# A change to a kernel

A Trainium2 kernel in raw Bass. Each change is traced through the code before it is run; then its result is given, and at the end why.

## The inputs

From the reference program:

~~~python
D_MODEL = 1024
BATCH = 1
SEQ = 1024
DEPTH = 1
DEC_BATCH = 8
DEC_SEQ = 1
PAST_LEN = 8192
PAGE_SIZE = 128
GDN_HEAD_DIM = 128
GDN_WIDTH = D_MODEL // 2
GDN_HEADS = GDN_WIDTH // GDN_HEAD_DIM
GDN_CHUNK = 64
CONV_WIDTH = 4
S5_CH_PER_GROUP = 16
S5_WIDTH = D_MODEL - GDN_WIDTH
S5_GROUPS = S5_WIDTH // S5_CH_PER_GROUP
S5_STATE = 64
MIX_WIDTH = GDN_WIDTH + S5_WIDTH
QKV_WIDTH = 3 * GDN_WIDTH
IN_COLS = QKV_WIDTH + GDN_WIDTH + 2 * GDN_HEADS + S5_WIDTH
N_EXPERTS = 16
N_EXPERT_GROUPS = 4
EXPERTS_PER_GROUP = N_EXPERTS // N_EXPERT_GROUPS
TOP_K = 2
D_EXPERT = 256
NORM_EPS = 1e-6
kernel_name = 'hymba_gdn_s5_grouped_moe_step'
~~~

The reference program's inputs, by name, type and shape:

~~~text
x_prompt: float32 [1, 1024, 1024]
x_sample: float32 [8, 1, 1024]
c_prompt: float32 [1, 1024]
c_sample: float32 [8, 1024]
state_conv: float32 [1, 8, 3, 1536]
state_gdn: float32 [1, 8, 4, 128, 128]
state_s5_re: float32 [1, 8, 32, 64]
state_s5_im: float32 [1, 8, 32, 64]
norm1_g: float32 [1, 1024]
norm2_g: float32 [1, 1024]
w_ada: float32 [1, 1024, 6144]
b_ada: float32 [1, 6144]
w_in: float32 [1, 1024, 2568]
conv_w: float32 [1, 4, 1536]
a_log: float32 [1, 4]
dt_bias: float32 [1, 4]
gdn_norm_g: float32 [1, 128]
s5_lambda_re: float32 [1, 32, 64]
s5_lambda_im: float32 [1, 32, 64]
s5_log_dt: float32 [1, 32]
s5_b_re: float32 [1, 32, 64, 16]
s5_b_im: float32 [1, 32, 64, 16]
s5_c_re: float32 [1, 32, 16, 64]
s5_c_im: float32 [1, 32, 16, 64]
s5_d: float32 [1, 512]
s5_glu_w: float32 [1, 512, 512]
s5_glu_b: float32 [1, 512]
s5_norm_g: float32 [1, 512]
w_out: float32 [1, 1024, 1024]
w_router: float32 [1024, 16]
b_router: float32 [16]
w_gate: float32 [1, 16, 1024, 256]
w_up: float32 [1, 16, 1024, 256]
w_down: float32 [1, 16, 256, 1024]
final_g: float32 [1024]
~~~

## The kernel

This version passes the check below. Parts that the changes do not touch are left out, as marked.

~~~python
from contextlib import ExitStack
import concourse.bass as bass
from concourse import mybir
ALU = mybir.AluOpType
ACT = mybir.ActivationFunctionType
AX = mybir.AxisListType
F32 = mybir.dt.float32
I32 = mybir.dt.int32
U32 = mybir.dt.uint32
P = 128
D = 1024
KD = D // P
SEQ = 1024
NT = SEQ // P
DEC = 8
T = SEQ + DEC
HEADS = 4
GW = 512
QKV = 3 * GW
MQ = QKV // P
# ... lines 21 to 24 left out
LAGS = 8
NCH = SEQ // LAGS
# ... lines 27 to 29 left out
SEG = T // 3
# ... lines 31 to 34 left out
    def did(self, ins, name=None):
        ins.then_inc(self.sem, 1)
        self.n += 1
        if name is not None:
            self.at[name] = self.n
    def wait(self, eng, name):
        eng.wait_ge(self.sem, self.at.get(name, 1))
    def drain(self, eng):
        if self.n:
            eng.wait_ge(self.sem, self.n)
def emit(nc, A, O, marks):
    ctx = ExitStack()
    def sem(name):
        return ctx.enter_context(nc.semaphore(name))
# ... lines 49 to 52 left out
    with ctx:
        sb = lambda name, shape, dt=F32: ctx.enter_context(nc.sbuf_tensor(name, shape, dt))
        ps = [ctx.enter_context(nc.psum_tensor(f"bank{i}", [P, 512], F32)) for i in range(8)]
        ident = sb("ident", [P, P])
        vecT = sb("vecT", [P, 117])
        modT = sb("modT", [P, 48, 9])
        hT = sb("hT", [P, KD, T])
        tail = sb("tail", [P, MQ, 3 + DEC])
        small = sb("small", [P, 64])
        cT = sb("cT", [P, KD, 9])
# ... lines 63 to 65 left out
        def room(flat):
            at = [0]
            def part(rows, *shape):
# ... lines 69 to 76 left out
                elif len(shape) == 3:
                    v = v.rearrange("p (a b c) -> p a b c", b=shape[1], c=shape[2])
                return v
            return part
        mid = ctx.enter_context(ExitStack())
        msb = lambda name, shape, dt=F32: mid.enter_context(nc.sbuf_tensor(name, shape, dt))
        V = msb("V", [P, GROUPS, LAGS, CH])
        Vd = msb("Vd", [DEC, GW])
# ... lines 85 to 89 left out
        Q1, Q2 = s5_room(P, 4, P), s5_room(P, 4, P)
        X0 = s5_room(P, GROUPS, DEC)
        J = s5_room(P, P)
        LC = s5_room(P, 2, GROUPS, LAGS + 1)
        LB = s5_room(P, 2, GROUPS, LAGS)
        rho, ph = s5_room(P, GROUPS), s5_room(P, 2, GROUPS)
        s5 = {n: A["s5_" + n][0] for n in ("lambda_re", "lambda_im", "log_dt", "b_re", "b_im", "c_re", "c_im", "d")}
        ROUND = 12582912.0
        mid2 = ctx.enter_context(ExitStack())
        msb = lambda name, shape, dt=F32: mid2.enter_context(nc.sbuf_tensor(name, shape, dt))
        ZO = msb("ZO", [P, 18, GW])
        Z, Og = ZO[:, 0:9, :], ZO[:, 9:18, :]
        X = ZO[:, :, :].rearrange("p i n -> p (i n)").rearrange("p (i d) -> p i d", d=D)
        gates = msb("gates", [P, 9, 8])
        qkvT = msb("qkvT", [P, MQ, T])
        upper = msb("upper", [P, P])
        neg_lo = msb("neg_lo", [P, P])
        big_up = msb("big_up", [P, P])
        bd = msb("bd", [P, 4, P])
# ... lines 109 to 115 stand in the diff
        newrows = crows[0:11, :]
        scratch = room(Og[:, :, :].rearrange("p i n -> p (i n)"))
        lamrow = scratch(GROUPS, 2, P)
        drow = scratch(GROUPS, CH)
        lr, li, dtl = (scratch(P, GROUPS) for _ in range(3))
        B1, wt = scratch(P, GROUPS, CH), scratch(P, GROUPS, CH)
# ... lines 122 to 128 stand in the diff
        w_cols = [0, 512, 1024, QKV, QKV + GW + 8]
        w_land, w_first = [sem("w_in_a"), sem("w_in_b")], sem("w_first")
        cland, vland = sem("c_land"), sem("vec_land")
        x_land = [sem(f"x_land{n}") for n in range(4)]
        ada_land = [[sem(f"ada_land{h}_{n}") for n in range(4)] for h in range(2)]
        XG = ((0, 1), (2, 3), (4, 5), (6, 7, 8))
        early = room(w_ring[:, 1].rearrange("p k n -> p (k n)"))
        crow, sq, vrow = early(9, D), early(P, D), early(117, P)
        ada_row, cP = early(P, 2, 512), early(P, KD, 32)
        A1 = Q1.rearrange("p q n -> p (q n)")[:, 0:72].rearrange("p (k n) -> p k n", k=KD)
        pickq = Q2.rearrange("p q n -> p (q n)")[:, 0:18].rearrange("p (n b) -> p n b", n=2)
        qflat = qkvT[:, :, :].rearrange("p m t -> p (m t)")
        vflat = V[:, :, :, :].rearrange("p g j c -> p (g j c)")
        w_ada = A["w_ada"][0].rearrange("(k p) n -> p k n", p=P)
        def ada_in(h, k):
            flat, at = (qflat, k) if h == 0 else (vflat, k) if k < 4 else (qflat, k + 4)
            return flat[:, at * D:(at + 1) * D].rearrange("p (n c) -> p n c", n=2)
        rows = [(A["b_ada"][0], 48), (A["norm1_g"][0], 8), (A["norm2_g"][0], 8),
                (A["conv_w"][0].rearrange("i n -> (i n)"), 48), (A["gdn_norm_g"][0], 1),
                (A["s5_norm_g"][0], 4)]
        gate_land, conv_land, conv_out = sem("gate_land"), sem("conv_land"), sem("conv_out")
        pe, act, dve, pool = steps("s2_pe"), steps("s2_act"), steps("s2_dve"), steps("s2_pool")
        with nc.Block() as block:
            @block.sync
            def _(sp):
                def load_ada(h):
                    for k in range(KD):
                        src = w_ada[:, k, 0:2 * D].rearrange("p (n h c) -> p h n c", n=2, h=2)[:, h]
                        sp.dma_start(ada_in(h, k), src).then_inc(ada_land[h][k // 2], 16)
                sp.dma_start(crow[0:1, :], A["c_prompt"]).then_inc(cland, 16)
                sp.dma_start(crow[1:9, :], A["c_sample"]).then_inc(cland, 16)
                for n, tiles in enumerate(XG):
                    for i in tiles:
                        if i < NT:
                            sp.dma_start(X[:, i, :], A["x_prompt"][0, i * P:(i + 1) * P, :]).then_inc(x_land[n], 16)
                        else:
                            sp.dma_start(X[0:DEC, NT, :], A["x_sample"].rearrange("b o d -> (b o) d")).then_inc(x_land[n], 16)
                load_ada(0)
                sp.dma_start(w_ring[:, 0, :, 0:256], w_in_v[:, :, 0:256]).then_inc(w_first, 16)
                load_ada(1)
# ... lines 169 to 175 stand in the diff
                dve.wait(sp, "hT1")
                for n, name in enumerate(("lambda_re", "lambda_im")):
                    for rep in range(2):
                        sp.dma_start(lamrow[:, n, rep * ST:(rep + 1) * ST], s5[name]).then_inc(s5_land, 16)
                sp.dma_start(dtl[:, :], s5["log_dt"].unsqueeze(0).to_broadcast([P, GROUPS])).then_inc(s5_land, 16)
                sp.dma_start(drow[:, :], s5["d"].rearrange("(g c) -> g c", c=CH)).then_inc(s5_land, 16)
                b_re, b_im = (s5[n].rearrange("g p c -> p g c") for n in ("b_re", "b_im"))
                for dst, src in ((B1[0:ST], b_re), (B1[ST:P], b_im), (B2[0:ST], b_im), (B2[ST:P], b_re)):
                    sp.dma_start(dst, src).then_inc(s5_land, 16)
                c_re, c_im = (s5[n].rearrange("(q g) c p -> (g c) q p", q=4) for n in ("c_re", "c_im"))
                for dst, src in ((crow1[:, :, 0:ST], c_re), (crow1[:, :, ST:P], c_im), (crow2[:, :, 0:ST], c_im), (crow2[:, :, ST:P], c_re)):
                    sp.dma_start(dst, src).then_inc(s5_c, 16)
                for n, name in enumerate(("state_s5_re", "state_s5_im")):
                    sp.dma_start(x0row[:, :, n * ST:(n + 1) * ST], A[name][0].rearrange("(x b) g p -> (b g) x p", x=2)).then_inc(s5_x0, 16)
                dve.wait(sp, "newrows")
                sp.dma_start(O["conv_p"][0, 0], newrows[0:3, :]).then_inc(conv_out, 16)
                sp.dma_start(O["conv_s"][0, :, 2, :], newrows[3:11, :]).then_inc(conv_out, 16)
                sp.dma_start(O["conv_s"][0, :, 0:2, :], A["state_conv"][0, :, 1:3, :]).then_inc(conv_out, 16)
                sp.wait_ge(conv_out, 48)
            @block.tensor
            def _(t):
# ... lines 197 to 199 left out
                for k in range(KD):
# ... lines 201 to 214 left out
                def ada(h):
# ... lines 216 to 220 left out
                    for k in range(KD):
                        if k % 2 == 0:
                            t.wait_ge(ada_land[h][k // 2], 32)
                        for n in range(2):
                            j = 32 * (2 * n + k % 2)
                            mm = t.matmul(ps[6][j:j + 32, :], cP[:, k, :], ada_in(h, k)[:, n, :], start=(k < 2), stop=(k >= KD - 2))
# ... lines 227 to 242 left out
                def qkv(m, s, ks):
                    q = m // 4
                    for k in ks:
                        mm = t.matmul(ps[3 * (m % 2) + s][:, 0:SEG], w_ring[:, q % 2, k, (m % 4) * P:(m % 4 + 1) * P],
                                      hT[:, k, s * SEG:(s + 1) * SEG], start=(k == 0), stop=(k == KD - 1))
                    return mm
                def modulated(h):
                    dve.wait(t, f"hT{h}")
                    act.wait(t, f"hT{h}")
                lo, hi = range(4), range(4, KD)
# ... lines 253 to 267 left out
                    for s in range(3):
                        mm = qkv(m, s, hi)
                    pe.did(mm, f"qkv{m}")
                    if m == 0:
                        dve.wait(t, "A1_1")
                        conv_state()
                for m in range(2, MQ):
                    q = m // 4
                    if m == 2:
                        t.wait_ge(w_land[0], 16)
                    elif m % 4 == 0:
                        t.wait_ge(w_land[q % 2], 16 * (q // 2 + 1))
                    act.wait(t, f"pre{m - 2}")
                    for s in range(3):
                        mm = qkv(m, s, range(KD))
                    pe.did(mm, f"qkv{m}")
                    if m % 4 == 3:
                        pe.at[f"chunk{q}"] = pe.n
                t.wait_ge(gate_land, 16)
# ... lines 287 to 293 stand in the diff
                t.wait_ge(s5_land, 16 * 10)
                t.transpose(ps[7][:, 0:GROUPS], lamrow[:, 0, :], ident[0:GROUPS, 0:GROUPS])
                t.transpose(ps[7][:, GROUPS:2 * GROUPS], lamrow[:, 1, :], ident[0:GROUPS, 0:GROUPS])
                pe.did(t.transpose(ps[7][0:CH, 64:96], drow[:, :], ident[0:GROUPS, 0:GROUPS]), "lam")
                t.wait_ge(s5_x0, 32)
                for n in range(2):
                    mm = t.transpose(ps[4][:, n * P:(n + 1) * P], x0row[:, n, :], ident[:, :])
                pe.did(mm, "x0")
                dve.wait(t, "gate_rows")
                for step in range(2):
                    q = 3 + step
                    t.wait_ge(w_land[q % 2], 16 * (q // 2 + 1))
                    for i in range(9):
                        n = P if i < NT else DEC
# ... lines 308 to 322 stand in the diff
                            dve.wait(t, "lam")
                            for q4 in range(4):
# ... lines 325 to 333 stand in the diff
                for m in range(MQ):
                    dst = ps[4 + m // 4]
                    mm = t.transpose(dst[0:11, (m % 4) * P:(m % 4 + 1) * P], tail[:, m, :], ident[:, :])
                pe.did(mm, "newrows")
            @block.scalar
            def _(a):
                at = 0
                for v, n in rows:
                    a.dma_start(vrow[at:at + n, :], v.rearrange("(m p) -> m p", p=P)).then_inc(vland, 16)
                    at += n
                a.wait_ge(cland, 32)
                act.did(a.activation(crow[:, :], crow[:, :], ACT.Silu), "silu_c")
                dve.wait(a, "clear_ss")
                def squares(i):
                    n = P if i < NT else DEC
                    a.wait_ge(x_land[min(i // 2, 3)], 32 if i < 6 else 48)
                    act.drain(a)
                    act.did(a.activation(sq[0:n, :], X[0:n, i, :], ACT.Square, accum_out=small[0:n, i:i + 1]), f"ss{i}")
                def root(part, name):
                    dve.wait(a, "ms" + name)
                    act.did(a.activation(small[:, part], small[:, part], ACT.Sqrt), "rms" + name)
                def evict(i):
                    n = P if i < NT else DEC
                    pe.wait(a, f"xT0_{i}")
                    act.did(a.activation(hT[:, 0:4, i * P:i * P + n], ps[i % 3][:, :].rearrange("p (k n) -> p k n", k=4)[:, :, 0:n], ACT.Copy), f"ev0_{i}")
# ... lines 359 to 368 left out
                for h in range(2):
# ... lines 370 to 374 left out
                    for k in (4 * h + 1, 4 * h + 3):
                        act.did(a.activation(hT[:, k, 0:SEQ], hT[:, k, 0:SEQ], ACT.Identity, scale=A1[:, k, 0:1], bias=modT[:, k, 0:1]), f"hT{h}")
                for m in range(MQ):
# ... lines 378 to 382 left out
                    for s in range(3):
                        act.did(a.activation(pre[:, m % 2, 3 + s * SEG:3 + (s + 1) * SEG],
                                             ps[3 * (m % 2) + s][:, 0:SEG], ACT.Copy), f"pre{m}")
                    if m >= 1:
                        dve.wait(a, f"conv{m - 1}")
                        act.did(a.activation(qkvT[:, m - 1, :], qkvT[:, m - 1, :], ACT.Silu))
                dve.wait(a, f"conv{MQ - 1}")
                act.did(a.activation(qkvT[:, MQ - 1, :], qkvT[:, MQ - 1, :], ACT.Silu))
                a.wait_ge(s5_land, 16 * 10)
                act.did(a.activation(dtl[:, :], dtl[:, :], ACT.Exp), "dt")
                for b in range(18):
                    if b == 2:
                        dve.wait(a, "xre")
                        act.did(a.activation(w4[:, 2], w4[:, 0], ACT.Exp), "r1")
                        act.did(a.activation(rho[:, :], w4[:, 0], ACT.Exp, scale=float(LAGS)))
                        dve.wait(a, "red")
                        act.did(a.activation(w4[:, 3], w4[:, 1], ACT.Sin))
                        act.did(a.activation(w4[:, 4], w4[:, 1], ACT.Sin, scale=0.5), "sin")
                    elif b == 3:
                        pe.wait(a, "Q")
                        act.did(a.activation(Q1[:, :, :].rearrange("p q n -> p (q n)"), ps[5][:, :], ACT.Copy))
                        act.did(a.activation(Q2[:, :, :].rearrange("p q n -> p (q n)"), ps[7][:, :], ACT.Copy), "Q")
                        pe.wait(a, "x0")
# ... lines 406 to 411 stand in the diff
                    elif i < NT:
                        act.did(a.activation(V[:, :, i, :], ps[b % 4][:, :].rearrange("p (g c) -> p g c", c=CH), ACT.Copy), f"zu{b}")
                    else:
                        act.did(a.activation(Vd[:, :], ps[b % 4][0:n, :], ACT.Copy), f"zu{b}")
            @block.gpsimd
            def _(g):
                pool.did(g.memset(ident[:, :], 0.0))
                pool.did(g.memset(cP, 0.0), "cT0")
                pool.drain(g)
                pool.did(g.affine_select(out=ident[:, :], in_=ident[:, :], compare_op=ALU.not_equal, fill=1.0,
                                         base=0, pattern=[[-1, P]], channel_multiplier=1), "ident")
# ... lines 423 to 428 stand in the diff
                pool.did(g.memset(Z[:, NT, :], 0.0), "pad")
                pool.did(g.memset(J[:, :], 0.0))
                pool.did(g.memset(LC[:, 0, :, 0:1], 1.0))
                pool.did(g.memset(LC[:, 1, :, 0:1], 0.0))
                pool.drain(g)
                pool.did(g.affine_select(out=J[:, :], in_=J[:, :], compare_op=ALU.not_equal, fill=-1.0, base=-ST,
                                         pattern=[[-1, P]], channel_multiplier=1))
                pool.drain(g)
                pool.did(g.affine_select(out=J[:, :], in_=J[:, :], compare_op=ALU.not_equal, fill=1.0, base=ST,
                                         pattern=[[-1, P]], channel_multiplier=1), "clear")
                pool.did(g.memset(pick[:, :, :], 0.0))
# ... lines 440 to 445 stand in the diff
                pool.did(g.memset(bd[:, :, :], 1.0))
                pool.drain(g)
                pool.did(g.affine_select(out=upper[:, :], in_=upper[:, :], compare_op=ALU.is_ge, fill=0.0,
                                         base=0, pattern=[[1, P]], channel_multiplier=-1))
                pool.did(g.affine_select(out=neg_lo[:, :], in_=neg_lo[:, :], compare_op=ALU.is_ge, fill=-BIG,
                                         base=0, pattern=[[1, P]], channel_multiplier=-1))
                pool.did(g.affine_select(out=big_up[:, :], in_=big_up[:, :], compare_op=ALU.is_ge, fill=0.0,
                                         base=0, pattern=[[1, P]], channel_multiplier=-1))
                for j, b in enumerate((16, 32, 64)):
                    blocks = bd[:, j, :].rearrange("p (n b) -> p n b", b=b)
                    pool.drain(g)
                    pool.did(g.affine_select(out=blocks, in_=blocks, compare_op=ALU.is_ge, fill=0.0,
                                             base=0, pattern=[[-b, P // b], [0, b]], channel_multiplier=1))
                    pool.drain(g)
                    pool.did(g.affine_select(out=blocks, in_=blocks, compare_op=ALU.is_ge, fill=0.0,
                                             base=b - 1, pattern=[[b, P // b], [0, b]], channel_multiplier=-1))
                for j in (3, 2, 1):
                    pool.drain(g)
                    pool.did(g.tensor_tensor(bd[:, j, :], bd[:, j, :], bd[:, j - 1, :], ALU.subtract))
            @block.vector
            def _(v):
# ... lines 467 to 469 left out
                turned = ps[7][:, 0:72].rearrange("p (k n) -> p k n", k=KD)
# ... lines 471 to 482 left out
                def evict(i):
                    n = P if i < NT else DEC
                    pe.wait(v, f"xT1_{i}")
                    dve.did(v.tensor_copy(hT[:, 4:KD, i * P:i * P + n], ps[3 + i % 3][:, :].rearrange("p (k n) -> p k n", k=4)[:, :, 0:n]), f"ev1_{i}")
# ... lines 487 to 498 left out
                def modulation(h):
# ... lines 500 to 513 left out
                    for k in (4 * h, 4 * h + 2):
                        dve.did(v.tensor_scalar(hT[:, k, 0:SEQ], hT[:, k, 0:SEQ], A1[:, k, 0:1], modT[:, k, 0:1], ALU.mult, ALU.add))
                    dve.did(v.tensor_tensor(hT[:, ks, SEQ:T], hT[:, ks, SEQ:T], A1[:, ks, 1:9], ALU.mult))
                    dve.drain(v)
                    dve.did(v.tensor_tensor(hT[:, ks, SEQ:T], hT[:, ks, SEQ:T], modT[:, ks, 1:9], ALU.add), f"hT{h}")
                modulation(0)
                modulation(1)
                pe.wait(v, "conv_state")
                dve.did(v.tensor_copy(convd[:, :, :, :].rearrange("p m i b -> p m b i"),
                                      ps[7][:, 0:24 * MQ].rearrange("p (m b i) -> p m b i", m=MQ, i=3)), "conv_state")
                dve.drain(v)
                for m in range(MQ):
                    act.wait(v, f"pre{m}")
                    w = [vecT[:, CONVW + i * MQ + m:CONVW + i * MQ + m + 1] for i in range(CW)]
                    y, yd = qkvT[:, m, 0:SEQ], qkvT[:, m, SEQ:T]
                    dve.did(v.tensor_copy(tail[:, m, :], pre[:, m % 2, SEQ:3 + T]))
                    dve.did(v.tensor_scalar(yd, convd[:, m, 0, :], w[0], None, ALU.mult))
                    dve.did(v.tensor_scalar(y, pre[:, m % 2, 0:SEQ], w[0], None, ALU.mult))
                    for i in range(1, CW):
                        dve.drain(v)
                        old = convd[:, m, i, :] if i < 3 else pre[:, m % 2, 3 + SEQ:3 + T]
                        dve.did(v.scalar_tensor_tensor(out=yd, in0=old, scalar=w[i], in1=yd, op0=ALU.mult, op1=ALU.add))
                        dve.did(v.scalar_tensor_tensor(out=y, in0=pre[:, m % 2, i:i + SEQ], scalar=w[i], in1=y,
# ... lines 537 to 543 stand in the diff
                        dve.drain(v)
                    dve.did(v.tensor_tensor(out, x, y, op), name)
                def ts(out, x, c1, c2, op1, op2, name=None):
                    dve.drain(v)
                    dve.did(v.tensor_scalar(out, x, c1, c2, op1, op2) if c2 is not None else v.tensor_scalar(out, x, c1, None, op1), name)
                v.wait_ge(s5_land, 16 * 10)
                v.wait_ge(s5_c, 64)
                dve.did(v.tensor_scalar(crow1[:, :, ST:P], crow1[:, :, ST:P], -1.0, None, ALU.mult))
                dve.did(v.tensor_scalar(crow2[:, :, :], crow2[:, :, :], -1.0, None, ALU.mult), "crow")
                dve.did(v.tensor_scalar(B2[0:ST], B2[0:ST], -1.0, None, ALU.mult))
                pe.wait(v, "lam")
                dve.did(v.tensor_copy(lr[:, :], ps[7][:, 0:GROUPS]))
                dve.did(v.tensor_copy(li[:, :], ps[7][:, GROUPS:2 * GROUPS]))
                dve.did(v.tensor_copy(D16[:, :], ps[7][0:CH, 64:96]), "lam")
                act.wait(v, "dt")
                tt(w(0), lr[:, :], dtl[:, :], ALU.mult, "xre")
                tt(w(1), li[:, :], dtl[:, :], ALU.mult)
                ts(w(5), w(1), 1.0 / PI2, ROUND, ALU.mult, ALU.add)
                ts(w(5), w(5), ROUND, None, ALU.subtract, None)
# ... lines 563 to 594 left out
                for k in range(2, LAGS + 1):
# ... lines 596 to 603 left out
                for k in range(LAGS):
                    dve.did(v.tensor_copy(LB[:, :, :, k], LC[:, :, :, LAGS - 1 - k]))
# ... lines 606 to 620 left out
        s2.close()
        s3 = ctx.enter_context(ExitStack())
        t3 = lambda name, shape: s3.enter_context(nc.sbuf_tensor(name, shape, F32))
# ... lines 624 to 630 left out
        sqT = t3("sqT", [P, T])
# ... lines 632 to 640 left out
        Y, vb, kTn, at, qg, kd = (hT[:, :, :].rearrange("p k t -> p (k t)")[:, n * 1024:(n + 1) * 1024]
# ... lines 642 to 644 left out
        S = t3("S", [P, HEADS, P])
        zland = sem("zland")
        SLOTS = 2 * T // P + EXPERTS
        REGION = -(-T // P)
        BLOCKS = EXPERTS * REGION + 4
        h2_d = dram("h2_d", (T, D))
        ids_d = dram("ids_d", (BLOCKS * P, 1), I32)
        ys_d = dram("ys_d", ((SLOTS + 4) * P, D))
        ids_zero, ids_clear = s3.enter_context(nc.sbuf_tensor("ids_zero", [P, BLOCKS], I32)), sem("ids_clear")
# ... lines 654 to 657 left out
        with nc.Block() as block:
# ... lines 659 to 673 left out
            def _(g):
# ... lines 675 to 679 left out
                for c in range(NT):
# ... lines 681 to 694 left out
                    for k in range(1, 4):
                        for l in range(2):
                            if k > 1:
                                pe.wait(g, f"Z{k - 1}_{c}_{l}")
                            elif c > 0:
# ... lines 700 to 702 left out
            def _(t):
                for m in range(2 * HEADS):
                    (dve if m % 2 else act).wait(t, f"sq{m}")
                    for x in range(3):
                        mm = t.matmul(ps[2 + x][0:8, 0:SEG], pick[:, m, :], hT[:, m, x * SEG:(x + 1) * SEG], start=(m == 0), stop=(m == 2 * HEADS - 1))
# ... lines 708 to 717 left out
                def scan_step(c, l, step):
                    b = c % 2
                    bank = ps[6 + l]
                    for hh in range(2):
                        h = 2 * l + hh
                        lo, hi = bank[:, hh * P:(hh + 1) * P], bank[:, 256 + hh * P:256 + (hh + 1) * P]
                        if step == 0:
# ... lines 725 to 728 left out
                        elif step == 1:
# ... lines 730 to 739 left out
                    pe.did(mm, f"{('ks', 'u', 'o')[step]}{c}_{l}")
                def scan(c, step):
                    if c >= 0:
                        for l in range(2):
                            scan_step(c, l, step)
# ... lines 745 to 831 left out
                for step in range(3):
                    if step == 0:
                        for l in range(2):
                            dve.wait(t, f"Y3_{NT - 1}_{l}")
                    scan(NT - 1, step)
            @block.scalar
            def _(a):
                for m in range(0, 2 * HEADS, 2):
                    act.did(a.activation(hT[:, m, :], qkvT[:, m, :], ACT.Square), f"sq{m}")
# ... lines 841 to 851 left out
                for x in range(3):
                    act.did(a.activation(sqT[0:8, x * SEG:(x + 1) * SEG], ps[2 + x][0:8, 0:SEG], ACT.Copy), "ss_rows")
# ... lines 854 to 858 left out
                def scan_u(c):
                    if c >= 0:
                        for l in range(2):
                            pe.wait(a, f"u{c}_{l}")
                            act.did(a.activation(u[:, l].rearrange("p h n -> p (h n)"), ps[6 + l][:, 256:512], ACT.Copy), f"u{c}_{l}")
                def flat(x):
                    return x.rearrange("p h n -> p (h n)")
                for c in range(NT):
# ... lines 867 to 875 left out
                    for l in range(2):
                        pe.wait(a, f"kTn{c}_{l}")
                        act.did(a.activation(flat(kTn[:, b, l]), ps[3 * l + 2][:, 0:256], ACT.Copy), f"kTn{c}_{l}")
                    scan_u(c - 1)
                    for l in range(2):
                        pe.wait(a, f"N{c}_{l}")
                        act.did(a.activation(flat(N[:, l]), ps[3 * l + 2][:, 0:256], ACT.Copy), f"N{c}_{l}")
                    for l in range(2):
                        pe.wait(a, f"NL2_{c}_{l}")
                        act.did(a.activation(NL2[:, l].rearrange("p k h n -> p (k h n)"), ps[3 * l][:, :], ACT.Copy), f"NL2_{c}_{l}")
                    for l in range(2):
                        pe.wait(a, f"NL4_{c}_{l}")
                        act.did(a.activation(NL4[:, l].rearrange("p k h n -> p (k h n)"), ps[3 * l][:, :], ACT.Copy), f"NL4_{c}_{l}")
                    for l in range(2):
                        pe.wait(a, f"L8_{c}_{l}")
                        act.did(a.activation(flat(L8[:, l]), ps[3 * l][:, 0:256], ACT.Copy), f"L8_{c}_{l}")
                    for l in range(2):
                        pe.wait(a, f"X{c}_{l}")
                        act.did(a.activation(flat(Xi[:, l]), ps[3 * l + 1][:, 0:256], ACT.Copy), f"X{c}_{l}")
                    for k in range(1, 4):
                        for l in range(2):
                            pe.wait(a, f"Z{k}_{c}_{l}")
                            act.did(a.activation(flat(Zi[:, l]), ps[3 * l][:, 0:256], ACT.Copy), f"Z{k}_{c}_{l}")
                scan_u(NT - 1)
            @block.vector
            def _(v):
                v.wait_ge(hp_land, 32)
                dve.did(v.tensor_tensor(sp_t[:, 0], gates[:, :, 4:8], bc(hp[:, 0, :], [P, 9, HEADS], 1), ALU.add), "absx")
                for m in range(1, 2 * HEADS, 2):
                    dve.did(v.tensor_tensor(hT[:, m, :], qkvT[:, m, :], qkvT[:, m, :], ALU.mult), f"sq{m}")
# ... lines 906 to 998 left out
        hflat = hT[:, :, :].rearrange("p k t -> p (k t)")
        Sd = qkvT[:, 0:DEC, 0:GW].rearrange("p b (h v) -> p b h v", h=HEADS)
        Km = qkvT[0:DEC, 2 * HEADS:MQ, 0:SEQ].rearrange("p h (b n) -> p h b n", b=DEC)
# ... lines 1002 to 1010 left out
        with nc.Block() as block:
# ... lines 1012 to 1020 left out
            def _(g):
# ... lines 1022 to 1027 left out
                for h in range(HEADS):
                    for col, m in ((kcol, HEADS + h), (qcol, h)):
                        pool.did(g.tensor_tensor(col[:, h], bc(qkvT[:, m, SEQ:T], [P, DEC, DEC]), d8, ALU.mult), "cols")
            @block.scalar
            def _(a):
# ... lines 1033 to 1035 left out
                for i in range(9):
# ... lines 1037 to 1041 left out
                    act.did(a.activation(hT[:, 0:HEADS, i * P:i * P + n], ps[i % 4][:, :].rearrange("p (h n) -> p h n", h=HEADS)[:, :, 0:n],
                                         ACT.Copy, scale=vecT[:, GNG:GNG + 1]), f"oT{i}")
            @block.tensor
            def _(t):
# ... lines 1046 to 1053 left out
                for h in range(HEADS):
                    t.transpose(ps[0][0:DEC, h * P:(h + 1) * P], qkvT[:, 2 * HEADS + h, SEQ:T], ident[:, :])
                    mm = t.transpose(ps[1][0:DEC, h * P:(h + 1) * P], qkvT[:, HEADS + h, SEQ:T], ident[:, :])
# ... lines 1057 to 1085 left out
            def _(v):
                def heads(ap):
                    return ap.rearrange("p (h n) -> p h n", h=HEADS)
                sqv = qkvT[:, 0:NT, GW:2 * GW]
# ... lines 1090 to 1150 left out
        s4 = ctx.enter_context(ExitStack())
        t4 = lambda name, shape: s4.enter_context(nc.sbuf_tensor(name, shape, F32))
        y1T = t4("y1T", [P, 4, T])
        Yt = t4("Yt", [P, 9, GW])
        s4a = ctx.enter_context(ExitStack())
        t4 = lambda name, shape: s4a.enter_context(nc.sbuf_tensor(name, shape, F32))
# ... lines 1157 to 1161 left out
        W = t4("W", [P, NG, LAGS, CH])
        Wt = t4("Wt", [P, NG, LAGS + 1, CH])
        CL2 = t4("CL", [P, 2, NG, LAGS + 1, CH])
        CS2 = t4("CS", [P, 2, NG, LAGS, CH])
        BM, BS = t4("BM", [P, NG, P]), t4("BS", [P, NG, P])
        Kt = t4("Kt", [CH, NG, LAGS, CH])
        TT = t4("TT", [P, NG, LAGS, CH])
        U = t4("U", [P, NG, P])
        Ud = t4("Ud", [P, NG, 2, DEC])
        Vq = t4("Vq", [DEC, NG, 2 * LAGS - 1, CH])
# ... lines 1172 to 1175 left out
        ada_col = [y1T[:, :, :].rearrange("p k n -> p (k n)")[:, 0:KD * 512].rearrange("p (k n) -> p k n", k=KD),
                   hT[:, 4:8, :].rearrange("p k n -> p (k n)")[:, 0:KD * 512].rearrange("p (k n) -> p k n", k=KD)]
        ada_col_land = [sem("ada_col_land0"), sem("ada_col_land1")]
        ada_row = z2[:, :, :].rearrange("p g n -> p (g n)")
        cP4, pick4 = t4("cP4", [P, KD, 32]), t4("pick4", [P, 9])
# ... lines 1181 to 1187 left out
        with nc.Block() as block:
            @block.sync
            def _(sp):
                for c in range(2):
                    load_ada(sp, c)
                for q in range(4):
# ... lines 1194 to 1198 left out
                    for j in range(LAGS):
                        sp.dma_start(TT[j * CH:(j + 1) * CH, :, j:LAGS, :], Kt[:, :, 0:LAGS - j, :]).then_inc(tt_land, 16)
# ... lines 1201 to 1210 left out
            def _(g):
# ... lines 1212 to 1223 left out
                def phases(q):
# ... lines 1225 to 1230 left out
                    while w < NCH:
                        step = w.bit_length()
                        dve.wait(g, f"e{q}_{step - 1}")
# ... lines 1234 to 1238 left out
                        pool.did(g.tensor_tensor(Es[:, :, w + 1:2 * w + 1], e3[:, :, 0:w], e4[:, :, 0:w], ALU.add), f"e{q}_{step}")
                        w *= 2
                phases(0)
                for q in range(4):
                    gs, Es = slice(q * NG, (q + 1) * NG), Es2[:, q % 2]
                    for bnk in range(2):
                        dve.wait(g, f"rot{q}_{bnk}")
                        part = slice(4 * bnk, 4 * bnk + 4)
                        pool.did(g.tensor_tensor(zin[:, part], zin[:, part], z2[:, part], ALU.add), f"zin{q}_{bnk}")
# ... lines 1248 to 1255 left out
            def _(t):
                pool.wait(t, "clear")
                for q in range(4):
# ... lines 1259 to 1271 left out
                    for x in range(NG):
                        for v_ in range(2):
                            sl = slice(LAGS - 1, 2 * LAGS - 1) if v_ == 0 else slice(0, LAGS)
# ... lines 1275 to 1280 left out
                    for x in range(NG):
                        mm = t.matmul(ps[4 + x // 4][0:CH, (x % 4) * P:(x % 4 + 1) * P], Bb[:, gs[x], :],
                                      CL[:, x, 0:LAGS, :].rearrange("p k c -> p (k c)"), start=True, stop=True)
# ... lines 1284 to 1304 left out
                    for c in (2 * q, 2 * q + 1):
                        t.wait_ge(ada_col_land[c % 2], 16 * (q + 1))
                        for k in range(KD):
# ... lines 1308 to 1314 left out
                    t.wait_ge(tt_land, 16 * LAGS * (q + 1))
                    for x in range(NG):
                        dst = ps[4 + x // 4][:, (x % 4) * P:(x % 4 + 1) * P]
                        t.matmul(dst, U[:, x, :], TT[:, x].rearrange("p j c -> p (j c)"), start=True, stop=False)
                        t.matmul(dst, Zc[:, x, :], CL[:, x, 1:LAGS + 1, :].rearrange("p k c -> p (k c)"), start=False, stop=False)
# ... lines 1320 to 1338 left out
            def _(a):
                for q in range(4):
# ... lines 1341 to 1343 left out
                    for bnk in range(2):
                        src = ps[bnk][:, :].rearrange("p (g n) -> p g n", g=4)
                        part = slice(4 * bnk, 4 * bnk + 4)
                        act.did(a.activation(BM[:, part, :], src, ACT.Copy))
                        act.did(a.activation(BS[:, part, 0:ST], src[:, :, ST:P], ACT.Copy))
                        act.did(a.activation(BS[:, part, ST:P], src[:, :, 0:ST], ACT.Copy, scale=-1.0), f"BM{q}")
# ... lines 1350 to 1352 left out
                    for bnk in range(2):
                        act.did(a.activation(U[:, 4 * bnk:4 * bnk + 4, :].rearrange("p g n -> p (g n)"), ps[2 + bnk][:, :], ACT.Copy))
                    act.did(a.activation(Ud[:, :, :, :].rearrange("p g v b -> p (g v b)"), ps[6][:, 0:2 * NG * DEC], ACT.Copy), f"U{q}")
                    pe.wait(a, f"x1_{q}")
                    act.did(a.activation(X1[:, :, q * NG:(q + 1) * NG].rearrange("p b g -> p g b"),
                                         ps[7][:, 0:NG * DEC].rearrange("p (g b) -> p g b", g=NG), ACT.Copy), f"x1_{q}")
                    pool.wait(a, f"zin{q}_1")
                    for c in range(2):
                        pe.wait(a, f"ada{2 * q + c}")
                        act.did(a.activation(ada_row[:, c * 512:(c + 1) * 512], ps[4 + c][:, :], ACT.Copy), f"ada_row{q}")
                    pe.wait(a, f"yp{q}")
                    for bnk in range(2):
                        c0 = (q * NG + 4 * bnk) * CH
                        for x in range(4):
                            act.did(a.activation(Yt[:, 0:LAGS, c0 + x * CH:c0 + (x + 1) * CH],
                                                 ps[4 + bnk][:, x * P:(x + 1) * P].rearrange("p (j c) -> p j c", j=LAGS), ACT.Gelu_apprx_tanh), f"yp{q}")
                    pe.wait(a, f"y{q}")
                    act.did(a.activation(Yt[0:DEC, LAGS, q * P:(q + 1) * P], ps[6][0:DEC, 0:P], ACT.Gelu_apprx_tanh), f"yd{q}")
                pe.wait(a, "states")
                act.did(a.activation(prow[:, :], ps[0][0:GROUPS, 0:P], ACT.Copy))
                act.did(a.activation(xrow[:, :, :].rearrange("p x n -> p (x n)"), ps[1][:, 0:256], ACT.Copy), "states")
            @block.vector
            def _(v):
# ... lines 1376 to 1381 left out
                def tables(q):
# ... lines 1383 to 1392 left out
                    table(W[:, :, :, :], Wt[:, :, 0:LAGS, :], LB, Bb[:, gs, :], B2[:, gs, :], LAGS, ALU.add, f"W{q}")
# ... lines 1394 to 1397 left out
                    dve.did(v.tensor_copy(Vq[:, :, LAGS - 1, :], Vd[:, q * P:(q + 1) * P].rearrange("b (g c) -> b g c", c=CH)), f"Vq{q}")
# ... lines 1399 to 1401 left out
                    table(CL, Wt[:, :, :, :], LC, q1, q2, LAGS + 1, ALU.add, f"CL{q}")
                    table(CS, Wt[:, :, 0:LAGS, :], LC, q2, q1, LAGS, ALU.subtract, None, first=1)
# ... lines 1404 to 1407 left out
                    while wd < NCH:
                        step = wd.bit_length()
                        pool.wait(v, f"e{q}_{step - 1}")
# ... lines 1411 to 1413 left out
                        tt(Ec[:, :, wd + 1:2 * wd + 1], e1[:, :, 0:wd], e2[:, :, 0:wd], ALU.subtract, f"e{q}_{step}")
                        wd *= 2
                tables(0)
                for q in range(4):
                    gs, Ec, Es = slice(q * NG, (q + 1) * NG), Ec2[:, q % 2], Es2[:, q % 2]
                    pe.wait(v, f"K{q}")
                    if q > 0:
                        v.wait_ge(tt_land, 16 * LAGS * q)
# ... lines 1422 to 1429 left out
                    for bnk in range(2):
                        part = slice(4 * bnk, 4 * bnk + 4)
                        src, turned = (ps[x + bnk][:, :].rearrange("p (g n) -> p g n", g=4) for x in (0, 2))
                        tt(zin[:, part], src, Ec[:, part, 1:NCH + 1], ALU.mult)
                        tt(z2[:, part], turned, Es[:, part, 1:NCH + 1], ALU.mult, f"rot{q}_{bnk}")
# ... lines 1435 to 1456 left out
        w_out = sb("w_out", [P, KD, D])
        w_r = sb("w_r", [P, KD, EXPERTS])
        b_r = sb("b_r", [P, EXPERTS])
        land6, rland = sem("land6"), sem("rland")
        s5s = ctx.enter_context(ExitStack())
        t5 = lambda name, shape: s5s.enter_context(nc.sbuf_tensor(name, shape, F32))
        glu_w, glu_b = t5("glu_w", [P, 4, GW]), t5("glu_b", [P, GW])
        G = t5("G", [P, 9, GW])
        gsq = t5("gsq", [P, GW])
        g_land = sem("glu_land")
        pe, act, dve = steps("s5_pe"), steps("s5_act"), steps("s5_dve")
        with nc.Block() as block:
            @block.sync
            def _(sp):
                sp.dma_start(glu_w[:, :, :], A["s5_glu_w"][0].rearrange("(k p) n -> p k n", p=P)).then_inc(g_land, 16)
                sp.dma_start(glu_b[:, :], A["s5_glu_b"][0:1, :].to_broadcast([P, GW])).then_inc(g_land, 16)
# ... lines 1473 to 1504 left out
            def _(a):
                for i in range(9):
                    n = P if i < NT else DEC
                    pe.wait(a, f"y1T{i}")
                    act.did(a.activation(y1T[:, :, i * P:i * P + n], ps[i % 2][:, :].rearrange("p (k n) -> p k n", k=4)[:, :, 0:n], ACT.Copy), f"y1T{i}")
# ... lines 1510 to 1523 left out
            def _(v):
# ... lines 1525 to 1536 left out
                dve.did(v.tensor_scalar(small[:, 10:19], small[:, 0:9], 1.0 / GW, EPS, ALU.mult, ALU.add), "ms")
# ... lines 1538 to 1543 left out
                for i in range(9):
                    n = P if i < NT else DEC
                    pe.wait(v, f"oT{i}")
                    dst = hT[:, 4:8, i:SEQ:LAGS] if i < NT else hT[:, 4:8, SEQ:T]
# ... lines 1548 to 1550 left out
        s6 = ctx.enter_context(ExitStack())
        t6 = lambda name, shape, dt=F32: s6.enter_context(nc.sbuf_tensor(name, shape, dt))
# ... lines 1553 to 1556 left out
        A2 = r6(P, KD, 9)
        h2T = V[:, :, :, :].rearrange("p g k c -> p (g k c)")[:, 3 * D:4 * D].rearrange("p (k n) -> p k n", k=KD)
        EE = [P, 9, EXPERTS]
        wgu = w_out[:, :, :].rearrange("p k n -> p (k n)").rearrange("p (b k n) -> p b k n", b=2, k=KD)
# ... lines 1561 to 1573 left out
        cnt, before = r6(*EE), r6(P, 10, EXPERTS)
# ... lines 1575 to 1594 left out
        xT = [moe_room(P, KD, P) for p in range(2)]
# ... lines 1596 to 1620 left out
        hflat2, wflat = (x[:, :, :].rearrange("p k t -> p (k t)") for x in (hT, w_out))
# ... lines 1622 to 1664 left out
        def moe_tensor(t):
# ... lines 1666 to 1668 left out
            def transposes(it, p, s):
# ... lines 1670 to 1672 left out
                for k in range(KD):
# ... lines 1674 to 1693 left out
            def body(it):
                for p in range(2):
# ... lines 1696 to 1703 left out
                    for k in range(KD):
                        mm = t.matmul(ps[2 + p][:, :], xT[p][:, k, :], wgu[:, bass.ds(buf, 1), k, :].rearrange("p o n -> p (o n)"),
                                      start=(k == 0), stop=(k == KD - 1))
# ... lines 1707 to 1718 left out
        def moe_scalar(a):
            def out(it, p, s):
# ... lines 1721 to 1723 left out
                a.activation(yo[p][:, 0:512], ps[5][:, :], ACT.Copy).then_inc(y_half, 1)
                a.activation(yo[p][:, 512:D], ps[6][:, :], ACT.Copy).then_inc(y_sb, 1)
# ... lines 1726 to 1738 left out
            def tail(it, s):
                out(it, 1, s)
                for p in range(2):
                    a.wait_ge(y_out[p], it * 16 + 16)
                    a.activation(sg[p][:, 0:1], sg[p][:, 0:1], ACT.Copy).then_inc(silu_sb if p == 0 else y_done, 1)
# ... lines 1744 to 1808 left out
        def fin_scalar(a):
            dve.wait(a, "combine")
            def diagonals(i):
                if i >= 2:
                    fpe.wait(a, f"mix{i - 2}")
                for j in range(2):
                    fact.did(a.activation(diag[:, i % 2, j, :], ident[:, :], ACT.Copy, scale=combine[:, i, j:j + 1]), f"diag{i}")
# ... lines 1816 to 1818 left out
            for half_ in range(2):
                c = slice(half_ * 512, (half_ + 1) * 512)
                fact.did(a.activation(gt2P[:, c], ps[2 + half_][:, :], ACT.Copy))
                fact.did(a.activation(gt2D[:, c], ps[(7, 4)[half_]][0:DEC, :], ACT.Copy), "gt2")
# ... lines 1823 to 1862 left out
        with nc.Block() as block:
# ... lines 1864 to 1907 left out
            def route_T(t, i):
# ... lines 1909 to 1912 left out
                for k in range(KD):
                    mm = t.transpose(ps[4 + k // 4][:, (k % 4) * P:(k % 4) * P + n], H2[0:n, i, k * P:(k + 1) * P], ident[0:n, 0:n])
                pe.did(mm, f"h2T{i}")
            def route(t, i):
# ... lines 1917 to 1920 left out
                for k in range(KD):
                    mm = t.matmul(ps[6][0:n, 0:EXPERTS], h2T[:, k, 0:n], w_r[:, k, :], start=(k == 0), stop=(k == KD - 1))
# ... lines 1923 to 1931 left out
            def _(t):
# ... lines 1933 to 1948 left out
                for i in range(9):
                    n = P if i < NT else DEC
                    for half_ in range(2):
# ... lines 1952 to 1954 left out
                        for k in range(KD):
                            mm = t.matmul(ps[b][0:n, :], hT[:, k, i * P:i * P + n], w_out[:, k, half_ * 512:(half_ + 1) * 512], start=(k == 0), stop=(k == KD - 1))
# ... lines 1957 to 1973 left out
            def _(a):
                for b in range(6):
                    n, half_ = b // 2, b % 2
                    pe.wait(a, f"row{b}")
                    act.did(a.activation(rowsP[:, n, half_ * 512:(half_ + 1) * 512], ps[b % 4][:, :], ACT.Copy))
                    act.did(a.activation(rowsD[:, n, half_ * 512:(half_ + 1) * 512], ps[4 + b % 4][0:DEC, :], ACT.Copy), f"row{b}")
                def route_copy(i):
                    n = P if i < NT else DEC
                    pe.wait(a, f"h2T{i}")
                    for half_ in range(2):
                        act.did(a.activation(h2T[:, 4 * half_:4 * half_ + 4, 0:n],
                                             ps[4 + half_][:, :].rearrange("p (k n) -> p k n", k=4)[:, :, 0:n], ACT.Copy), f"h2T{i}")
# ... lines 1986 to 2173 left out
_OUTS = [("y_p", (1, SEQ, D)), ("y_s", (DEC, 1, D)), ("conv_p", (1, 1, CW - 1, QKV)), ("gdn_p", (1, 1, HEADS, P, P)),
         ("re_p", (1, 1, GROUPS, ST)), ("im_p", (1, 1, GROUPS, ST)), ("conv_s", (1, DEC, CW - 1, QKV)),
# ... lines 2176 to 2193 left out
~~~

## The check

Each version is built for the chip and then run in the instruction-level simulator with its race detector on. The run must end, and the outputs must be finite and agree with the reference within bounds. A version can fail by a data race, a semaphore race, a deadlock, NaN or inf, wrong values, a read of memory that it has not written, or a refusal by the build. The simulator fills memory that was never written with NaN and refuses most reads of bytes that still belong to an earlier tile. The race detector takes semaphore waits and drains, with what follows from them, as order. Queue order serves between TensorE's matmuls and transposes, except in the row-tile case below; on another engine it does not order a compute instruction's write after an earlier compute instruction's read, whatever the distance. It also counts as data races, when nothing orders them, two engines on one PSUM bank and 32-partition quadrant, reads included; two matmuls from different row tiles of one tiling mode into one bank and quadrant; and two Pool instructions in which different Q7 cores both read or both write the same 16 partitions, the cores being counted from each operand's start partition. A wait on an engine's compute instruction covers its earlier compute instructions. Most reads of SBUF or PSUM bytes last written under another tensor's name are refused, padding included.

## Change 1, to the kernel above

~~~diff
--- before.py
+++ after.py
@@ -109,7 +109,7 @@
         pick = msb("pick", [P, 8, 8])
         s2 = ctx.enter_context(ExitStack())
         w_ring = s2.enter_context(nc.sbuf_tensor("w_ring", [P, 2, KD, 512], F32))
-        w_gates = s2.enter_context(nc.sbuf_tensor("w_gates", [P, KD, 8], F32))
+        w_gates = s2.enter_context(nc.sbuf_tensor("w_gates", [P, KD, 32], F32))
         pre = s2.enter_context(nc.sbuf_tensor("pre", [P, 2, 3 + T], F32))
         convd = s2.enter_context(nc.sbuf_tensor("convd", [P, MQ, 3, DEC], F32))
         crows = s2.enter_context(nc.sbuf_tensor("crows", [3 * DEC, QKV], F32))
@@ -122,7 +122,10 @@
         crow1, crow2 = scratch(P, 4, P), scratch(P, 4, P)
         x0row = scratch(P, 2, P)
         w4 = scratch(P, 12, GROUPS)
-        gate_rows = scratch(8, T)
+        gate_rows = scratch(P, T)
+        decT = scratch(P, KD, 32)
+        P8 = pick8 = scratch(P, 8)
+        zu_part = pre[:, 0, 0:512]
         s5_land, s5_x0, s5_c = sem("s5_land"), sem("s5_x0"), sem("s5_c")
         w_in_v = A["w_in"][0].rearrange("(k p) n -> p k n", p=P)
         BIG = 1e30
@@ -169,7 +172,8 @@
                 sp.dma_start(crows[:, :], A["state_conv"][0].rearrange("b i n -> (b i) n")).then_inc(conv_land, 16)
                 sp.dma_start(w_ring[:, 0, :, 256:512], w_in_v[:, :, 256:512]).then_inc(w_land[0], 16)
                 with nc.allow_non_contiguous_dma(reason="eight gate columns"):
-                    sp.dma_start(w_gates[:, :, :], w_in_v[:, :, QKV + GW:QKV + GW + 8]).then_inc(gate_land, 16)
+                    pool.wait(sp, "w_gates")
+                    sp.dma_start(w_gates[:, :, 0:8], w_in_v[:, :, QKV + GW:QKV + GW + 8]).then_inc(gate_land, 16)
                 for q in range(1, 5):
                     pe.wait(sp, f"chunk{q - 2}" if q >= 2 else "adaT1")
                     sp.dma_start(w_ring[:, q % 2], w_in_v[:, :, w_cols[q]:w_cols[q] + 512]).then_inc(w_land[q % 2], 16)
@@ -287,7 +291,8 @@
                 act.wait(t, f"pre{MQ - 2}")
                 for x in range(3):
                     for k in range(KD):
-                        mm = t.matmul(ps[x][0:8, 0:SEG], w_gates[:, k, :], hT[:, k, x * SEG:(x + 1) * SEG], start=(k == 0), stop=(k == KD - 1))
+                        j = 32 * (k % 4)
+                        mm = t.matmul(ps[x][j:j + 32, 0:SEG], w_gates[:, k, :], hT[:, k, x * SEG:(x + 1) * SEG], start=(k < 4), stop=(k >= 4))
                 pe.did(mm, "gate_rows")
                 act.wait(t, f"pre{MQ - 1}")
                 dve.wait(t, "conv_state")
@@ -308,15 +313,19 @@
                         b = 9 * step + i
                         if b >= 4:
                             act.wait(t, f"zu{b - 4}")
-                        for k in range(KD):
-                            if i == NT:
-                                tok = hT[:, k, SEQ:T]
-                            elif step == 0:
-                                tok = hT[:, k, i * P:(i + 1) * P]
-                            else:
-                                tok = hT[:, k, i:SEQ:LAGS]
-                            mm = t.matmul(ps[b % 4][0:n, :], tok, w_ring[:, q % 2, k, :],
-                                          start=(k == 0), stop=(k == KD - 1))
+                        if i == NT:
+                            pool.wait(t, "decT")
+                            for k in range(KD):
+                                j = 32 * (k % 4)
+                                mm = t.matmul(ps[4][j:j + 32, :], decT[:, k, :], w_ring[:, q % 2, k, :], start=(k < 4), stop=(k >= 4))
+                            pe.did(mm, f"part{step}")
+                            act.wait(t, f"part{step}")
+                            mm = t.matmul(ps[b % 4][0:n, :], pick8, zu_part, start=True, stop=True)
+                        else:
+                            for k in range(KD):
+                                tok = hT[:, k, i * P:(i + 1) * P] if step == 0 else hT[:, k, i:SEQ:LAGS]
+                                mm = t.matmul(ps[b % 4][0:n, :], tok, w_ring[:, q % 2, k, :],
+                                              start=(k == 0), stop=(k == KD - 1))
                         pe.did(mm, f"zu{b}")
                         if b == 1:
                             dve.wait(t, "crow")
@@ -325,9 +334,10 @@
                                 t.transpose(ps[5][:, q4 * P:(q4 + 1) * P], crow1[:, q4, :], ident[:, :])
                                 mm = t.transpose(ps[7][:, q4 * P:(q4 + 1) * P], crow2[:, q4, :], ident[:, :])
                             pe.did(mm, "Q")
+                            pool.wait(t, "decT")
                             for x in range(9):
                                 m = P if x < NT else DEC
-                                mm = t.transpose(ps[6][0:m, x * 8:x * 8 + 8], gate_rows[:, x * P:x * P + m], ident[0:8, 0:8])
+                                mm = t.matmul(ps[6][0:m, x * 8:x * 8 + 8], gate_rows[:, x * P:x * P + m], pick8, start=True, stop=True)
                             pe.did(mm, "gates")
                 dve.wait(t, "gates")
                 act.wait(t, "Q")
@@ -406,6 +416,9 @@
                         act.did(a.activation(X0[:, :, :].rearrange("p g (x b) -> p x b g", x=2),
                                              ps[4][:, 0:256].rearrange("p (x b g) -> p x b g", x=2, b=4), ACT.Copy), "X0")
                     i, n = b % 9, P if b % 9 < NT else DEC
+                    if i == NT:
+                        pe.wait(a, f"part{b // 9}")
+                        act.did(a.activation(zu_part, ps[4][:, :], ACT.Copy), f"part{b // 9}")
                     pe.wait(a, f"zu{b}")
                     if b < 9:
                         act.did(a.activation(Z[0:n, i, :], ps[b % 4][0:n, :], ACT.Silu), f"zu{b}")
@@ -423,6 +436,7 @@
                 pool.drain(g)
                 for n in range(2):
                     pool.did(g.tensor_tensor(pickq[:, n], ident[:, 64 * n:64 * n + 9], ident[:, 64 * n + 32:64 * n + 41], ALU.add), "pickq")
+                pool.did(g.memset(w_gates[:, :, :], 0.0), "w_gates")
                 pool.did(g.memset(gates[:, NT, :], 0.0))
                 pool.did(g.memset(pre[:, :, 0:3], 0.0))
                 pe.wait(g, "xT1_8")
@@ -440,6 +454,16 @@
                 pool.drain(g)
                 pool.did(g.affine_select(out=pick[:, :, :], in_=pick[:, :, :], compare_op=ALU.not_equal, fill=1.0,
                                          base=0, pattern=[[1, 8], [-1, 8]], channel_multiplier=0))
+                for j in range(4):
+                    pool.drain(g)
+                    if j == 0:
+                        pool.did(g.tensor_copy(P8, ident[:, 0:8]))
+                    else:
+                        pool.did(g.tensor_tensor(P8, P8, ident[:, 32 * j:32 * j + 8], ALU.add))
+                dve.wait(g, "hT1")
+                pool.did(g.memset(decT, 0.0))
+                pool.drain(g)
+                pool.did(g.tensor_copy(decT[:, :, 0:DEC], hT[:, :, SEQ:T]), "decT")
                 pool.did(g.memset(upper[:, :], 1.0))
                 pool.did(g.memset(neg_lo[:, :], 0.0))
                 pool.did(g.memset(big_up[:, :], BIG))
@@ -537,7 +561,7 @@
                                                        op0=ALU.mult, op1=ALU.add), f"conv{m}")
                 pe.wait(v, "gate_rows")
                 for x in range(3):
-                    dve.did(v.tensor_copy(gate_rows[:, x * SEG:(x + 1) * SEG], ps[x][0:8, 0:SEG]), "gate_rows")
+                    dve.did(v.tensor_copy(gate_rows[:, x * SEG:(x + 1) * SEG], ps[x][:, 0:SEG]), "gate_rows")
                 w = lambda n: w4[:, n]
                 def tt(out, x, y, op, name=None, wait=True):
                     if wait:
~~~

### Trace

1. The hunks in order.
- `w_gates` grows from [P,KD,8] to [P,KD,32], 256 to 1024 B a partition.
- `gate_rows` becomes (P,T). New in `scratch`: `decT` (P,8,32) and `P8 = pick8` (P,8). `zu_part` aliases `pre[:,0,0:512]`.
- Sync waits for pool "w_gates", then loads columns 0:8.
- Gate matmuls go to ps[0..2] in quadrants 32*(k%4).
- The decode tile (i == NT) goes through ps[4], `zu_part` and `pick8`.
- The gates step uses matmuls with `pick8` into ps[6] instead of transposes.
- ACT gains a copy from ps[4] to `zu_part`, named part0/part1.
- Pool gains the `w_gates` memset, the build of P8, a wait on dve "hT1", and the decT memset and copy.
- DVE copies all 128 partitions of ps[x][:,0:SEG].

2. Does the scratch room still hold? Og holds 9*512 = 4608 floats a partition. Counted by free size: lamrow 256, drow 16, lr/li/dtl 96, B1 and wt 1024, crow1/crow2 1024, x0row 256, w4 384, gate_rows 1032. That is 4088. decT adds 256 and P8 adds 8, giving 4352. The body of `part` is left out; by free size, 256 floats remain.

3. SBUF total, in floats. The first tensors (ident 128, vecT 117, modT 432, hT 8256, tail 132, small 64, cT 72) give 9201. V and Vd add 4608. The printed s5_room parts add 2592. ZO is 9216, gates 72, qkvT 12384, the three masks 384, bd 512, pick 64. w_ring is 8192, w_gates now 256, pre 2070, convd 288, crows 1536. The sum is 51375 floats, 205,500 B. The unprinted B2, Bb and D16, at the shapes their use shows, add about 1040 floats, giving 209,660 B against about 212,992. The remaining allocations in the left-out lines cannot be counted. The visible sum leaves about 3.3 KB, so space is a residual risk and not a finding.

4. Who writes `w_gates` before it is read? Pool runs `g.memset(w_gates[:, :, :], 0.0)` under "w_gates". Sync runs `pool.wait(sp, "w_gates")`, then the DMA into 0:8 that increments gate_land by 16. PE has `t.wait_ge(gate_land, 16)`. The memset therefore precedes the DMA, and the DMA precedes the read. Columns 8:32 are zero. The memset stands before `pe.wait(g, "xT1_8")`, with only the identity and pickq work printed ahead of it, so the sync wait closes no cycle.

5. Gate matmuls by hand, x=0. k=0..3 start in partitions 0, 32, 64 and 96. k=4..7 add into the same four quadrants without start. The Trainium skill's PSUM page says a first matmul clears written bits by bank and the quadrants it writes, so k=1's start leaves k=0's sum alone. Each lhsT is [128,32] and uses all rows, so the tiles differ in column only and the row-tile collision does not arise. The last reader of ps[0..2] is pre10 on ACT, closed by `act.wait(t, f"pre{MQ - 2}")`. DVE reads after `pe.wait(v, "gate_rows")`, and every one of the 128 partitions has been written.

6. Is P8 the right selector? j=0 copies `ident[:, 0:8]`; j=1, 2, 3 add columns 32, 64 and 96 onward, each after a pool drain. P8[p,r] is 1 exactly for p = 32j+r. All these operands start at partition 0, so each Q7 core keeps its own partitions. The bytes are in ZO at floats 8952..8959, inside X tile 8. Pool has passed `pe.wait(g, "xT1_8")`; the transposes of tile 8 are X's final use there, following the squares and normalization. The left-out PE lines hold the exact order, but the pad memset at Z[:,8], over X tile 4, relies on the same wait.

7. decT: does it see the final hT? For h=0 and h=1, DVE multiplies and adds `hT[:, ks, SEQ:T]`, the last add being named hT{h}. ACT's modulation touches 0:SEQ only. `dve.wait(g, "hT1")` thus covers all eight k of the decode columns. The memset, a drain and the copy into 0:8 follow, so columns 8:32 are zero and written. The later pool masks are now delayed behind hT1. Can hT1 need one of them? "clear", "pad", "pickq" and "ident" are issued before the new wait. The bd and upper masks are not used by any printed step before hT1. No cycle is visible.

8. Gates. PE has waited for dve "gate_rows" before the step loop, and at b=1 runs `pool.wait(t, "decT")`, which also covers P8. For x=0 the lhsT is gate_rows[:,0:128] and the rhs is [128,8], so the output is [128,8] in ps[6] columns 0:8. For x=8, m=8 and the columns are 64:72. Summing p = 32j+r over j restores the sum over k; rows outside the selector are zero and finite. Each matmul's start clears bits, but nothing accumulates later, so the earlier columns keep their data.

9. Decode tile, step 0, b=8. PE waits for ACT zu4. ACT's last read of ps[4] before this is the X0 copy at b=3, which is earlier on ACT than zu4 and so covered. Eight matmuls fill all four quadrants of ps[4] over 512 columns. PE signals part0 and waits for ACT part0. ACT at b=8 has i == NT, waits for part0, copies ps[4] to `zu_part` and signals; only then does it wait for zu8. The two waits alternate and do not cross. PE's final matmul is lhsT [128,8], rhs [128,512], into ps[0][0:8], which was freed by zu4.

10. Step 1, b=17. PE waits for ACT zu13, refills ps[4] and signals part1. ACT read ps[4] for part0, and PE waited for that. ACT rewrites `zu_part` after `pe.wait(a, "part1")`, which is later on PE than zu8, the previous reader. The result goes to ps[1]. The names match, since b//9 gives 0 and 1. newrows uses ps[4] only after PE has waited for ACT part1.

11. Is `pre[:,0]` free when ACT first overwrites it? DVE's last reads of pre[:,0] are the tail copy and taps of m=10. ACT ran `dve.wait(a, f"conv{MQ - 1}")` before the b loop, and conv11 is later than both. The pool memset of pre columns 0:3 precedes those DVE reads of the same bytes. DMA does not touch pre. This closes.

12. Widened gate_rows. Partitions 8..127 at floats 7664..8695 of ZO overlap X tiles 7 and 8, consumed long before the convolutions finish. The DVE copy starts at partition 0 from PSUM to SBUF and is legal. The pool operands (w_gates, P8, decT, hT, ident) are all in SBUF, so GpSimd may use them. ACT reads fp32 from PSUM and writes SBUF.

13. Weighing. The algebra matches for both split sums, and every new buffer has a writer and an ordered first read. The riskiest new access is ACT's write of `zu_part` over pre, closed by the wait on conv11 and, the second time, by `pe.wait(a, "part1")`. What remains is SBUF space, with 768 B more against a total not wholly printed, and the unseen order around X. The forecast is a pass.

Verdict before the run: it passes the check (chance of passing: 84 in 100).

### Result

The version passed the check.

## Why change 1 passed

A near version failed with a data race:

~~~text
RaceCondition: Single-core race (core 0)
READ(ZO) without proper synchronization with prior op WRITE(ZO) which is Pool instruction #25, but this READ is only synchronized with Pool instructions through #14.
Prior Instruction I-1079 :  PL TensorTensor wait:S[s2_pool]>=19 out=[dt.float32@ZO_set+8952:[[9216, 128], [1, 8]]] in=[dt.float32@ZO_set+8952:[[9216, 128], [1, 8]], dt.float32@ident_set+96:[[128, 128], [1, 8]]] op=AluOpType.add  update:S[s2_pool]++1
[cut]
~~~

From that version to this one:

~~~diff
--- before.py
+++ after.py
@@ -335,4 +335,5 @@
                                 mm = t.transpose(ps[7][:, q4 * P:(q4 + 1) * P], crow2[:, q4, :], ident[:, :])
                             pe.did(mm, "Q")
+                            pool.wait(t, "decT")
                             for x in range(9):
                                 m = P if x < NT else DEC
~~~

`pick8` is the same tile as `P8`, which Pool builds in `ZO` by one copy and three adds. PE first reads it at b == 1, in `t.matmul(ps[6][0:m, x * 8:x * 8 + 8], gate_rows[:, x * P:x * P + m], pick8, start=True, stop=True)`. The easiest break is that read. The replaced transposes used `ident` and needed no new Pool result. The other wait for "decT" stands under `if i == NT`, first met at b == 8, so it is too late for this read.

The added `pool.wait(t, "decT")` keeps it right: "decT" is named after all four `P8` writes, and a wait on an engine's compute instruction covers its earlier compute instructions.

The near version lacked just that line. Its message names the write I-1079, a Pool TensorTensor add on `ZO` at 8952 with `ident` at 96, which is the j == 3 step. The offset recounts as 4608 + 4088 + 256 = 8952. The read is ordered only through Pool #14, while the write is #25. The message does not name the reader; it is likely the first `pick8` matmul of the gates step.

The deciding rule, that a cross-engine read needs a wait reaching the producing write, comes from the message and from the Trainium skill's overview, which calls unsynced concurrent access to one memory a real hazard.

On a chip. No chip run of this version is shown, and a pass in the simulator leaves that open.

The trace in hindsight. The forecast was right. Step 8 decided it: "at b=1 runs `pool.wait(t, "decT")`, which also covers P8" is the exact line that the near version lacks. Step 6 placed `P8` at floats 8952..8959, and the message's address confirms that.

Step 4 is false where it says "only the identity and pickq work printed ahead of it": `g.memset(cP, 0.0)` is printed there too. It adds no wait on sync, so the conclusion stands. Step 3 is slightly low on the unprinted tensors: `D16` takes `ps[7][0:CH, 64:96]`, which is 32 floats, so with 512 each for `B2` and `Bb` the addition is 1056 and the total 209,724 B, not 209,660. About 3.3 KB is still left. The other numbers recount, among them 4352 and 51375.

Step 13 ranked `zu_part` as the riskiest access, while the run shows the `pick8` read as one that breaks.

Steps 2, 3, 6 and 13 rested partly on left-out lines, for the room's packing, the space total and the order around `X`. The pass settles these for the simulator.

To carry over. When a transpose by an old constant becomes a matmul by a selector that another engine builds late, find the first loop trip that reads the selector and check that a wait for its last write precedes that read, not only a later branch.
